# A change to a kernel

A Trainium2 kernel in Tile. Each change is traced through the code before it is run; then its result is given, and at the end why.

## The inputs

From the reference program:

~~~python
D_MODEL = 1024
BATCH = 1
SEQ = 256
DEPTH = 2
CHUNK = 64
N_A = DEPTH // 2
N_B = DEPTH - N_A
N_DENSE = (DEPTH + 1) // 2
N_MOE = DEPTH // 2
GMLP_CHUNK = 128
A_FFN = 6 * D_MODEL
A_HALF = A_FFN // 2
A_GROUPS = 8
A_GROUP_DIM = A_HALF // A_GROUPS
B_HEAD_DIM = 64
B_HEADS = D_MODEL // B_HEAD_DIM
Q_BLOCK = 128
D_FF = ((8 * D_MODEL // 3 + 255) // 256) * 256
N_EXPERTS = 8
TOP_K = 2
D_EXPERT = 7 * D_MODEL // 2
RMS_EPS = 1e-6
NEG_INF = -1e30
kernel_name = "yoco_gmlp_fox_moe_trunk"
_drawn_inputs = setup_inputs
def setup_inputs(seed: int = 0) -> dict:
    key = jax.random.key(seed)
    ks = jax.random.split(key, 24)
    def dense(k, shape, fan_in, s=1.0):
        return jax.random.normal(k, shape, jnp.float32) * (s * fan_in ** -0.5)
    def gain(k, shape):
        return 1.0 + 0.02 * jax.random.normal(k, shape, jnp.float32)
    return {
        "x": jax.random.normal(ks[0], (BATCH, SEQ, D_MODEL), jnp.float32),
        "a_norm_g": gain(ks[1], (N_A, D_MODEL)),
        "a_w_in": dense(ks[2], (N_A, D_MODEL, A_FFN), D_MODEL),
        "a_v_norm_g": gain(ks[3], (N_A, A_HALF)),
        "a_w_spatial": dense(ks[4], (N_A, A_GROUPS, GMLP_CHUNK, GMLP_CHUNK), GMLP_CHUNK, 0.5),
        "a_b_spatial": 1.0 + 0.1 * jax.random.normal(ks[5], (N_A, A_GROUPS, GMLP_CHUNK), jnp.float32),
        "a_w_out": dense(ks[6], (N_A, A_HALF, D_MODEL), A_HALF),
        "f_norm_g": gain(ks[7], (N_DENSE, D_MODEL)),
        "f_w_in": dense(ks[8], (N_DENSE, D_MODEL, 2 * D_FF), D_MODEL),
        "f_w_out": dense(ks[9], (N_DENSE, D_FF, D_MODEL), D_FF),
        "kv_norm_g": gain(ks[10], (D_MODEL,)),
        "kv_w": dense(ks[11], (D_MODEL, 2 * D_MODEL + B_HEADS), D_MODEL),
        "kv_b_f": 4.0 + 0.1 * jax.random.normal(ks[12], (B_HEADS,), jnp.float32),
        "k_norm_g": gain(ks[13], (B_HEAD_DIM,)),
        "b_norm_g": gain(ks[14], (N_B, D_MODEL)),
        "b_w_in": dense(ks[15], (N_B, D_MODEL, 2 * D_MODEL), D_MODEL),
        "q_norm_g": gain(ks[16], (N_B, B_HEAD_DIM)),
        "b_w_out": dense(ks[17], (N_B, D_MODEL, D_MODEL), D_MODEL),
        "m_norm_g": gain(ks[18], (N_MOE, D_MODEL)),
        "m_w_router": dense(ks[19], (N_MOE, D_MODEL, N_EXPERTS), D_MODEL),
        "m_w_in": dense(ks[20], (N_MOE, N_EXPERTS, D_MODEL, 2 * D_EXPERT), D_MODEL),
        "m_w_out": dense(ks[21], (N_MOE, N_EXPERTS, D_EXPERT, D_MODEL), D_EXPERT),
    }
def setup_inputs(seed=0):
    import zlib
    import numpy as np
    out = dict(_drawn_inputs(seed))
    spreads = {}
    factors = {'a_v_norm_g': 3.438,
     'kv_norm_g': 8.0,
     'kv_b_f': 3.807,
     'k_norm_g': 5.066,
     'b_norm_g': 4.507,
     'q_norm_g': 8.0,
     'm_norm_g': 2.68}
    for name, (base, spread) in spreads.items():
        noise = np.random.default_rng([zlib.crc32(name.encode()), seed]).standard_normal(out[name].shape)
        drawn = base * np.exp(spread * noise) if base else spread * noise
        out[name] = __import__('jax').numpy.asarray(drawn.astype(out[name].dtype))
    for name, factor in factors.items():
        out[name] = (out[name] * factor).astype(out[name].dtype)
    return out
~~~

## The kernel

This version passes the check below. Parts that the changes do not touch are left out, as marked.

~~~python
from contextlib import ExitStack
import numpy as np
import concourse.bacc as bacc
import concourse.bass as bass
import concourse.tile as tile
from concourse import mybir
from concourse._compat import with_exitstack
from concourse.bass_utils import run_bass_kernel_spmd
from concourse.masks import make_identity
F32 = mybir.dt.float32
F32R = mybir.dt.float32r
BF16 = mybir.dt.bfloat16
# ... lines 13 to 16 left out
AX = mybir.AxisListType
P = 128
D = 1024
KT = D // P
T = 256
TT = T // P
A_HALF = 3072
GD = 384
# ... lines 25 to 27 left out
NH = 16
HD = 64
# ... lines 30 to 34 left out
HE = HD + 2
BIG = TT * NH * HE
UNIT = 2048
HALF = 1024
N_BIG = 14
N_PARTS = 6
MAGIC = float(0x5F3759DF)
class Stream:
    def __init__(self, nc, big, parts_pool, units, depth):
        self.nc, self.big, self.pool, self.units = nc, big, parts_pool, units
        self.raw, self.parts = [], []
        self.low = nc.vector
        self.next = self.col = 0
        self.set_depth(depth)
    def set_depth(self, depth):
        self.depth = depth
        self.fill()
    def fill(self):
        while len(self.raw) < self.depth and self.next < len(self.units):
            u = self.units[self.next]
            self.next += 1
            if callable(u):
                u()
                continue
            f = u.shape[1]
            t = self.big.tile([P, BIG], F32, name="w_raw", tag="big")
            self.nc.sync.dma_start(t[:, :f], u)
            self.raw.append((t, f))
    def split(self):
        rest = self.split_high()
        return bool(rest and rest())
    def split_high(self):
        if not self.raw:
            return None
        t, f = self.raw[0]
        n = f if f <= HALF else f // 2
        src = t[:, self.col : self.col + n]
        hi = self.pool.tile([P, HALF], F32R, name="w_hi", tag="hi")
        lo = self.pool.tile([P, HALF], F32R, name="w_lo", tag="lo")
        self.nc.scalar.copy(hi[:, :n], src)
        self.parts.append((hi[:, :n], lo[:, :n]))
        self.col += n
        done = self.col == f
# ... lines 78 to 86 stand in the diff
    def ahead(self, held=0, limit=N_PARTS):
        while len(self.parts) < min(N_PARTS - held, limit) and self.split():
            pass
    def take(self, held=0, limit=N_PARTS):
        self.ahead(held + 1 if self.parts else held, limit)
        return self.parts.pop(0)
    def take_one(self):
# ... lines 94 to 99 stand in the diff
    ctx.enter_context(tc.manual_schedule())
    PS = bass.MemoryType.PSUM
    const = ctx.enter_context(tc.tile_pool(name="const", bufs=1))
    bigp = ctx.enter_context(tc.tile_pool(name="bigp", bufs=N_BIG))
# ... lines 104 to 109 stand in the diff
    ps_acc = ctx.enter_context(tc.tile_pool(name="psacc", bufs=4, space=PS))
    def mm_bank():
        return ps_mm.tile([P, 512], F32, name="mm", tag="mm")
    def aux_bank():
        return ps_aux.tile([P, 512], F32, name="aux", tag="aux")
    def acc_bank():
        return ps_acc.tile([P, 512], F32, name="acc", tag="acc")
    def big(dt, name):
        return bigp.tile([P, BIG], dt, name=name, tag="big")
    def bigT(dt, name):
# ... lines 120 to 122 left out
    def tok(t):
        return slice(t * P, (t + 1) * P)
# ... lines 125 to 128 left out
    side = []
    def pop_side(n=1):
        for _ in range(n):
            if side:
                side.pop(0)()
    gain = {}
    def gain_tile():
        return gains.tile([P, D], F32, name="gain", tag="gain")
# ... lines 137 to 140 left out
    h = const.tile([P, TT, D], F32, name="h")
# ... lines 142 to 147 left out
    pa = ga.enter_context(tc.tile_pool(name="pa", bufs=1))
    pb = ga.enter_context(tc.tile_pool(name="pb", bufs=2))
    def load_group(g):
        def go():
            gvs[g] = pb.tile([P, GD], F32, name="gv", tag="gv", bufs=1)
            nc.sync.dma_start(gvs[g], a["a_gv"][g * GD : (g + 1) * GD].partition_broadcast(P))
            wsps[g] = pb.tile([P, P], F32, name="wsp", tag="wsp", bufs=1)
            nc.sync.dma_start(wsps[g], a["a_sp"][g])
        return go
    units = []
    units += [a["a_in"][8, 0][:, : 2 * GD], a["a_in"][8, 0][:, 2 * GD :]]
    units += [lambda: nc.sync.dma_start(h[:, 1, :], a["x"][P:T, :]), a["a_in"][8, 1]]
    for c in range(9, 16):
        units += [a["a_in"][c, 0], a["a_in"][c, 1]]
    units += [load_group(0)]
    for g in range(NG + 1):
        if g < NG:
            units += [a["a_in"][g, 0], a["a_in"][g, 1]]
            if g == NG - 3:
                units += [lambda: load_gain("f_g")]
        if g > 0:
            units += [a["a_out2"][g - 1], a["a_out1"][g - 1]]
    for c in range(NF + 1):
        if c < NF:
            units += [a["f_in"][c, 0], a["f_in"][c, 1]]
        if c > 0:
            units += [a["f_out"][c - 1]]
    units += [a["kv_in"][c, hf] for c in (0, 1) for hf in (0, 1)]
    units += [a["q_in"][c, hf] for c in (0, 1) for hf in (0, 1)]
    units += [a["kv_in"][2, hf] for hf in (0, 1)]
# ... lines 178 to 194 stand in the diff
    wr = const.tile([P, KT * NE], F32, name="wr")
    wr2 = const.tile([P, KT, 2 * NE], F32R, name="wr2")
    def count_up(shape, pattern, base, step, name):
        t = const.tile(shape, F32, name=name)
        nc.gpsimd.iota(t, pattern, base=base, channel_multiplier=step, allow_small_or_imprecise_dtypes=True)
        return t
    iota_e = count_up([P, NE], [[1, NE]], 0, 0, "iota_e")
    iota_1 = count_up([P, T], [[1, T]], 1, 0, "iota_1")
    number = count_up([P, TT], [[P, TT]], 1, 1, "number")
    strict = const.tile([P, P], BF16, name="strict")
# ... lines 205 to 208 left out
    def router_weights():
        nc.gpsimd.dma_start(wr, a["wr"])
        wr3 = wr.rearrange("p (k n) -> p k n", k=KT)
        nc.scalar.copy(wr2[:, :, :NE], wr3)
        nc.vector.tensor_sub(wr2[:, :, NE:], wr3, wr2[:, :, :NE].bitcast(F32))
    def rsqrt(y, ss, scale, steps=False):
# ... lines 215 to 217 left out
        todo = [
            lambda: nc.vector.tensor_scalar(v, ss, scale, EPS, ALU.mult, ALU.add),
            lambda: nc.vector.tensor_scalar(y.bitcast(I32), v.bitcast(I32), -0.5, MAGIC, ALU.mult, ALU.add),
# ... lines 221 to 224 left out
        def newton(c):
            nc.vector.scalar_tensor_tensor(y[:, c], t[:, c], 1.5, y[:, c], ALU.add, ALU.mult)
        for _ in range(3):
            if n > TT:
                todo += [
                    lambda: nc.vector.tensor_mul(t, y, y),
                    lambda: nc.vector.tensor_mul(t, v, t),
                    lambda: newton(slice(0, n)),
                ]
            else:
                todo += [lambda i=i, f=f: f(slice(i, i + 1)) for f in (square_, newton) for i in range(n)]
# ... lines 236 to 242 left out
    def square(t, room=None):
        sq = xn_tile() if room is None else room
        nc.scalar.activation(sq, h[:, t, :], AF.Square, accum_out=ssh[:, t : t + 1])
    def times_gain(xn, t, b, g):
        cs = slice(b * 512, (b + 1) * 512)
        nc.vector.tensor_mul(xn[:, cs], h[:, t, cs], g[:, cs])
    def xn_tile():
        return xnp.tile([P, D], F32, name="xn", tag="xn")
    def normed(t, r, g):
        xn = xn_tile()
        nc.vector.scalar_tensor_tensor(xn, h[:, t, :], r[:, t : t + 1], g, ALU.mult, ALU.mult)
        return xn
    def to_T_half(xn, t, x, b):
        pt = aux_bank().rearrange("p (k n) -> p k n", k=4)
        for k in range(4):
            nc.tensor.transpose(pt[:, k], xn[:, (4 * b + k) * P : (4 * b + k + 1) * P], ident)
        oh = x[0][:, 4 * b : 4 * b + 4, tok(t)]
        ol = x[1][:, 4 * b : 4 * b + 4, tok(t)]
        nc.scalar.copy(oh, pt)
        nc.vector.tensor_sub(ol, pt, oh.bitcast(F32))
    def to_T(xn, t, x):
        for b in range(2):
            to_T_half(xn, t, x, b)
# ... lines 266 to 271 left out
    def natural(bank, x, n, evac, mid=None):
        ps = [bank() for _ in range(TT)]
        for q in range(4):
# ... lines 275 to 279 left out
            if mid is not None and q == 1:
                mid()
            pop_side()
        ws.ahead(1)
        for t in range(TT):
            evac(t, ps[t][:, :n])
    def some_k(ps, x, n, w, t, k0, k1):
        for k in range(k0, k1):
            if k // 2 == len(w):
                w.append(ws.take_one())
            c = k % 2 * n
            mm3(ps[t][:, :n], at(x, k, t), cols(w[k // 2], c, c + n), k == 0, k == KT - 1)
    def natural_first(bank, x, n, evac, halves):
        ps = [bank() for _ in range(TT)]
# ... lines 294 to 299 left out
        ws.ahead(4)
        some_k(ps, x, n, w, 1, 0, 8)
        ws.ahead(1)
        for t in range(TT):
            evac(t, ps[t][:, :n])
    def last_out(part, w, acc, g, x, also=None):
        xn = [xn_tile() for _ in range(TT)]
        def add(t, b):
            hs = h[:, t, b * 512 : (b + 1) * 512]
            nc.vector.tensor_add(hs, hs, acc[t][b])
            times_gain(xn[t], t, b, g)
        for b in range(2):
            for k in w:
                part(k, w[k], 0, b)
            add(0, b)
        for k in w:
            part(k, w[k], 1, 0)
        to_T(xn[0], 0, x)
        add(1, 0)
        ws.split()
        if also is not None:
            also(xn[0], 0)
        for k in w:
            part(k, w[k], 1, 1)
        add(1, 1)
        return [lambda b=b: to_T_half(xn[1], 1, x, b) for b in range(2)], xn[1]
# ... lines 326 to 330 left out
    nothing = acc_bank()
    nc.vector.memset(zeros, 0.0)
    idle()
    def first_norm(t):
        pts = []
        for b in range(2):
            pts.append(aux_bank().rearrange("p (k n) -> p k n", k=4))
# ... lines 338 to 340 left out
        ks = [slice(4 * b, 4 * b + 4) for b in range(2)]
        def hi(b):
            nc.scalar.copy(x[0][:, ks[b], tok(t)], xg[:, ks[b]])
        def lo(b, eng):
            eng.tensor_sub(x[1][:, ks[b], tok(t)], xg[:, ks[b]], x[0][:, ks[b], tok(t)].bitcast(F32))
        for b in range(2):
            nc.vector.tensor_mul(xg[:, ks[b]], pts[b], g_a[:, ks[b], None].to_broadcast([P, 4, P]))
        hi(0)
        lo(0, nc.vector)
        if t == 0:
            idle()
            ws.split()
# ... lines 353 to 358 stand in the diff
    def vcol(t, c):
        o = ((c % 2) * TT + t) * GD
        return vbig[c // 2][:, o : o + GD]
    ssv = pa.tile([P, TT, NG], F32, name="ssv")
    rstd = None
    def norms():
        nonlocal rstd
        rstd = small.tile([P, TT], F32, name="rstd", tag="rstd")
        rsqrt(rstd, ssh, 1.0 / D)
    def warm(func):
        nc.scalar.activation(spare, spare, func)
    def evac_v(c):
        def go(t, ps):
            nc.scalar.activation(vcol(t, c), ps, AF.Gelu, scale=rstd[:, t : t + 1])
            junk = pb.tile([P, GD], F32, name="junk", tag="junk")
# ... lines 374 to 377 left out
    ps, w = [mm_bank() for _ in range(TT)], []
# ... lines 379 to 390 left out
    warm(AF.Gelu)
    ws.ahead(1)
    for t in range(TT):
        evac_v(0)(t, ps[t][:, :GD])
    for c in range(1, NG):
        natural(mm_bank if c % 2 == 0 else acc_bank, x, GD, evac_v(c))
    ss = pa.tile([P, TT], F32, name="ssum")
    rv = pa.tile([P, TT], F32, name="rv")
    nc.vector.tensor_reduce(ss, ssv, AX.X, ALU.add)
    rsqrt(rv, ss, 1.0 / A_HALF)
    yT = {}
    def out_a(g, k, w, t, bs=(0, 1)):
        for b in bs:
            mm3(acc[t][b], at(yT[g], k, t), cols(w, b * 512, (b + 1) * 512), g == 0 and k == 0, g == NG - 1 and k == 2)
    ready = {}
    def prepare(g):
        if g == NG:
            return
        wsp, gv = wsps.pop(g), gvs.pop(g)
        nc.vector.memset(wsp[64:128, 0:64], 0.0)
        todo = [(wsp, pb.tile([P, P], F32R, name="wsh", tag="wsh"), pb.tile([P, P], F32R, name="wsl", tag="wsl"))]
        v2 = big(F32R, "vs")
        for t in range(TT):
            vn = pb.tile([P, GD], F32, name="vn", tag="junk")
            nc.vector.scalar_tensor_tensor(vn, vcol(t, g), rv[:, t : t + 1], gv, ALU.mult, ALU.mult)
            todo.append((vn, *(v2[:, (2 * t + i) * GD : (2 * t + i + 1) * GD] for i in range(2))))
        for src, hi, _ in todo:
            nc.scalar.copy(hi, src)
        for src, hi, lo in todo:
            nc.vector.tensor_sub(lo, src, hi.bitcast(F32))
# ... lines 421 to 424 left out
    def gated(g):
        ut, sp = [], []
        def evac(t, ps):
            u = pb.tile([P, GD], F32, name="u", tag="u")
            nc.scalar.activation(u, ps, AF.Gelu, scale=rstd[:, t : t + 1])
            ut.append(u)
        natural(mm_bank if g else acc_bank, x, GD, evac)
        wsg, *vs = ready.pop(g)
        for t in range(TT):
            sp.append(aux_bank()[:, :GD])
            mm3(sp[t], wsg, vs[t], True, True)
        for t in range(TT):
            nc.vector.scalar_tensor_tensor(ut[t], sp[t], bs[:, g : g + 1], ut[t], ALU.add, ALU.mult)
        return ut
    def transposed_a(g, ys):
        y2 = big(F32R, "y")[:, : 6 * T].rearrange("p (i k n) -> p i k n", i=2, k=3)
        yT[g] = y2[:, 0], y2[:, 1]
        for t in range(TT):
            pt = aux_bank()[:, : 3 * P].rearrange("p (k n) -> p k n", k=3)
# ... lines 444 to 446 left out
            nc.scalar.copy(oh, pt)
            nc.vector.tensor_sub(ol, pt, oh.bitcast(F32))
    first = gated(0)
    side += [lambda: None, lambda: transposed_a(0, first), lambda: prepare(1)]
    for g in range(1, NG):
        ys = gated(g)
        prepare(g + 1)
        if g == 1:
            acc = [[acc_bank() for _ in range(2)] for _ in range(TT)]
# ... lines 456 to 458 left out
                out_a(g - 1, k, w, t)
            if k == 0:
                transposed_a(g, ys)
    x = pairT("xf")
    w = {k: ws.take(held=k) for k in range(3)}
    ws.ahead(3)
    halves, _ = last_out(lambda k, w, t, b: out_a(NG - 1, k, w, t, (b,)), w, acc, gain["f_g"], x)
    load_gain("kv_g")
    ga.close()
# ... lines 468 to 475 stand in the diff
        return g
    gT = {}
    def out_f(c, k, w, t, bs=(0, 1)):
        for b in bs:
            mm3(acc[t][b], at(gT[c], k, t), cols(w, b * 512, (b + 1) * 512), c == 0 and k == 0, c == NF - 1 and k == 1)
    def transposed_f(c, gs):
        gT[c] = (
            pb.tile([P, 2, T], F32R, name="gh", tag="gh"),
            pb.tile([P, 2, T], F32R, name="gl", tag="gl"),
        )
        pt = aux_bank().rearrange("p (k n) -> p k n", k=2)
        for t in range(TT):
            for k in range(2):
                nc.tensor.transpose(pt[:, k, tok(t)], gs[t][:, k * P : (k + 1) * P], ident)
        nc.scalar.copy(gT[c][0], pt)
        nc.vector.tensor_sub(gT[c][1], pt, gT[c][0].bitcast(F32))
    prev = []
    for c in range(NF):
        cur = []
        def evac(t, ps):
            cur.append(swiglu_gate(pb, ps, rstd[:, t : t + 1]))
        if c == 0:
            warm(AF.Silu)
            natural_first(acc_bank, x, 512, evac, [halves[0], lambda: [halves[1](), square(0), square(1), norms()]])
        else:
            natural(mm_bank, x, 512, evac, lambda: transposed_f(c - 1, prev))
            if c == 1:
                acc = [[acc_bank() for _ in range(2)] for _ in range(TT)]
# ... lines 504 to 509 left out
        prev = cur
        if c == NF - 3:
            ws.set_depth(4)
    w = {k: ws.take(held=k) for k in range(2)}
    ws.ahead(3)
    x = pairT("xkv")
    halves, _ = last_out(lambda k, w, t, b: out_f(NF - 1, k, w, t, (b,)), w, acc, gain["kv_g"], x)
    load_gain("b_g")
    gf.close()
    gb = ExitStack()
    pa = gb.enter_context(tc.tile_pool(name="ba", bufs=1))
    pb = gb.enter_context(tc.tile_pool(name="bb", bufs=2))
    p3 = gb.enter_context(tc.tile_pool(name="bc", bufs=3))
# ... lines 523 to 528 stand in the diff
    nc.gpsimd.dma_start(gq, a["q_g"].partition_broadcast(P))
    nc.gpsimd.dma_start(bf, a["b_f"].partition_broadcast(P))
    u01 = pa.tile([P, TT, T], F32, name="u01")
    nc.gpsimd.memset(u01, 1.0)
    for t in range(TT):
        nc.gpsimd.affine_select(
            u01[:, t, :], u01[:, t, :], [[1, T]], ALU.is_ge, 0.0, base=-t * P, channel_multiplier=-1
        )
    mask = pa.tile([P, 3 * P], F32, name="mask")
    nc.gpsimd.memset(mask, 0.0)
# ... lines 539 to 541 left out
    wfh = pa.tile([P, KT, NH], F32R, name="wfh")
    wfl = pa.tile([P, KT, NH], F32R, name="wfl")
    def into(dst, c, scaled):
        def go(t, ps):
            o = dst(t, c)
            ps = ps.rearrange("p (h d) -> p h d", d=HD)
            if scaled:
                nc.scalar.activation(o, ps, AF.Copy, scale=rstd[:, t : t + 1])
            else:
                nc.scalar.copy(o, ps)
        return go
    def head_norm(x, gain_, name):
        ss = pa.tile([P, TT * NH], F32, name=name + "ss")
        r = pa.tile([P, TT * NH], F32, name=name + "r")
        shape = [P, NH, HD]
        def heads(t):
            return x[:, t, :, 0:HD]
        def squares(t):
            sq = xnp.tile([P, D], F32, name="hsq", tag="xn").rearrange("p (h d) -> p h d", d=HD)
            nc.scalar.activation(sq, heads(t), AF.Square)
            nc.vector.tensor_reduce(ss[:, t * NH : (t + 1) * NH], sq, AX.X, ALU.add)
        def by_rstd(t):
            rt = r[:, t * NH : (t + 1) * NH]
# ... lines 565 to 567 left out
        return (
            [lambda t=t: squares(t) for t in range(TT)]
            + [lambda: rsqrt(r, ss, 1.0 / HD)]
# ... lines 571 to 575 left out
    def part_of(x):
        return lambda t, c: x[:, t, 8 * c : 8 * c + 8, 0:HD]
    def heads_T(x, xT, hd, bank=aux_bank):
        pt = bank().rearrange("p (k n) -> p k n", k=2)
        for k in range(2):
            for t in range(TT):
                nc.tensor.transpose(pt[:HE, k, tok(t)], x[:, t, hd + k, :], ident)
        i = hd % KT
        nc.scalar.copy(xT[hd // KT][:HE, i : i + 2, :], pt[:HE])
# ... lines 585 to 590 left out
    fT = pa.tile([NH, T], F32, name="fT")
    def forget():
        wf3 = wf.rearrange("p (k n) -> p k n", k=KT)
        router_weights()
        nc.scalar.copy(wfh, wf3)
        nc.vector.tensor_sub(wfl, wf3, wfh.bitcast(F32))
        nc.vector.tensor_scalar(gq, gq, -(HD**-0.5), None, op0=ALU.mult)
    def forget_mm():
        pf = aux_bank()[:NH, :T]
# ... lines 600 to 602 left out
    def sm(name):
        return pa.tile([P, TT, NH], F32, name=name)
    z, e1, s1, s2, q1, lf = sm("z"), sm("e1"), sm("s1"), sm("s2"), sm("q1"), sm("lf")
    def forget_z():
        pz = aux_bank()[:, : TT * NH].rearrange("p (t n) -> p t n", t=TT)
        for t in range(TT):
            nc.tensor.transpose(pz[:, t], fT[:, tok(t)], ident[:NH, :NH])
            nc.vector.scalar_tensor_tensor(z[:, t], pz[:, t], rstd[:, t : t + 1], bf, ALU.mult, ALU.add)
        nc.vector.scalar_tensor_tensor(e1, z, -1.0, z, ALU.mult, ALU.max)
        nc.scalar.activation(e1, e1, AF.Exp, scale=-1.0)
    def forget_log():
        nc.vector.tensor_scalar(s1, e1, 2.0, None, op0=ALU.add)
# ... lines 615 to 618 left out
        for n in (13, 11, 9, 7, 5, 3):
            nc.vector.scalar_tensor_tensor(q1, q1, 1.0 / n, s2, ALU.add, ALU.mult)
        nc.vector.scalar_tensor_tensor(q1, q1, 1.0, s1, ALU.add, ALU.mult)
        nc.vector.tensor_scalar(z, z, 0.0, None, op0=ALU.min)
        nc.vector.scalar_tensor_tensor(lf, q1, -2.0, z, ALU.mult, ALU.add)
    def forget_sum():
        pc = aux_bank()[:, : TT * NH].rearrange("p (t n) -> p t n", t=TT)
        nc.tensor.matmul(pc[:, 0], u01[:, 0, 0:P], lf[:, 0], start=True, stop=True)
        for t in range(TT):
            nc.tensor.matmul(pc[:, 1], u01[:, t, P:T], lf[:, t], start=t == 0, stop=t == TT - 1)
        nc.vector.tensor_scalar(qn[:, :, :, HD], pc, -1.0, None, op0=ALU.mult)
        nc.vector.tensor_copy(kn[:, :, :, HD + 1], pc)
    def both(*fs):
        return lambda: [f() for f in fs]
    side += [
# ... lines 634 to 638 left out
    natural(acc_bank, x, 512, into(part_of(kn), 1, True))
    side += head_norm(kn, gk, "k")
    side.insert(2, forget_z)
    side.insert(4, forget_log)
    load_gain("m_g")
    qn = heads("qn")
    nc.gpsimd.memset(qn[:, :, :, HD + 1], 1.0)
    nc.gpsimd.memset(kn[:, :, :, HD], 1.0)
    natural(mm_bank, xb, 512, into(part_of(qn), 0, False))
    side += [forget_sum]
    natural(acc_bank, xb, 512, into(part_of(qn), 1, False))
    ws.set_depth(3)
    kT = [bigT(F32, "kT") for _ in range(2)]
    qpieces = head_norm(qn, gq, "q")
    kpieces = [lambda i=i: heads_T(kn, kT, i) for i in range(0, NH, 2)]
    side += [both(q, *kpieces[i : i + 2]) for q, i in zip(qpieces[:4], range(0, 8, 2))] + qpieces[4:]
    vn = bigN(F32, "vn")
    v_into = [
        into(lambda t, c: vn[:, t, c * 512 : (c + 1) * 512].rearrange("p (h d) -> p h d", d=HD), c, True)
# ... lines 658 to 662 left out
    todo = list(range(0, NH, 2))
    for db in range(KT):
        w = ws.take()
        pg = acc_bank()[:, :T]
# ... lines 667 to 669 left out
        if side:
            pop_side()
        else:
            heads_T(qn, qT, todo.pop(0))
    warm(AF.Exp)
    og = (bigT(F32R, "ogh"), bigT(F32R, "ogl"))
    ws.set_depth(4)
# ... lines 677 to 679 left out
    blocks = ((0, slice(0, P)), (1, slice(P, 3 * P)))
    def scores(hd):
        ps = aux_bank()[:, : 3 * P]
        q, k = (x[hd // KT][:HE, hd % KT] for x in (qT, kT))
        for t, cs in blocks:
            nc.tensor.matmul(ps[:, cs], q[:, tok(t)], k[:, : (t + 1) * P], start=True, stop=True)
        return ps
    def exps(hd, ps):
        pr = ring(hd % 3)
        mx = p3.tile([P, 2], F32, name="mx", tag="mx")
        dn = p3.tile([P, 2], F32, name="dn", tag="dn")
        for t, cs in blocks:
            nc.vector.tensor_tensor_reduce(
                out=pr[:, cs], in0=ps[:, cs], in1=mask[:, cs], scale=1.0, scalar=FAR,
                op0=ALU.add, op1=ALU.min, accum_out=mx[:, t : t + 1],
            )
        for t, cs in blocks:
            nc.scalar.activation(
                pr[:, cs], pr[:, cs], AF.Exp, bias=mx[:, t : t + 1], scale=-1.0, accum_out=dn[:, t : t + 1]
            )
        return pr, dn
    def probs(pr, dn):
        nc.vector.reciprocal(dn, dn)
        for t, cs in blocks:
            nc.vector.tensor_scalar(pr[:, cs], pr[:, cs], dn[:, t : t + 1], None, op0=ALU.mult)
    def probs_T(hd, pr):
        pt = mm_bank()[:, : 3 * P]
        for c in range(3):
            nc.tensor.transpose(pt[:, c * P : (c + 1) * P], pr[:, c * P : (c + 1) * P], ident)
# ... lines 709 to 742 stand in the diff
        for q in range(4):
            w = ws.take()
            for t in range(TT):
                for k2 in range(2):
                    k = 2 * q + k2
                    mm3(ps[t], at(x, k, t), cols(w, k2 * 512, (k2 + 1) * 512), k == 0, k == KT - 1)
                    if k == KT - 1:
                        v_into[1](t, ps[t])
                    yield
    ws.low = nc.gpsimd
    pieces = last_values()
    for st in range(NH - 1):
        attend(st)
        for _ in range(2 if st < 5 else 1):
            next(pieces, None)
        if todo:
            heads_T(qn, qT, todo.pop(0), acc_bank)
    acc = [[acc_bank() for _ in range(2)] for _ in range(TT)]
    def out_b(k, w, t, bs=(0, 1)):
        for b in bs:
            mm3(acc[t][b], at(og, k, t), cols(w, b * 512, (b + 1) * 512), k == 0, k == KT - 1)
    N_LAST = 3
    for k in range(KT - N_LAST):
        if k < 4:
            attend(NH - 1 + k)
        if k == 3:
            ws.low = nc.vector
            ws.set_depth(10)
# ... lines 771 to 774 left out
    ws.ahead(N_LAST)
    xr = pairT("xr")
    xns = {}
    def parts_of(xn, t):
        hi = xnp.tile([P, D], F32R, name="xnh", tag="xn")
        square(t, hi)
        nc.scalar.copy(hi, xn)
        pool, tag = (gains, "gain") if t else (xnp, "xn")
        lo = pool.tile([P, D], F32R, name="xnl", tag=tag)
        nc.vector.tensor_sub(lo, xn, hi.bitcast(F32))
# ... lines 785 to 793 stand in the diff
    slot = pa.tile([P, TT, NE], F32, name="slot")
    info = pa.tile([P, TT, NE, 6], F32R, name="info")
    most = pa.tile([P, 1], I32, name="most")
    l2 = pa.tile([P, TT, 2, NE], F32, name="l2")
    lg = pa.tile([P, TT, NE], F32, name="rlg")
    top = pa.tile([P, TT, 8], F32, name="top")
    idx = pa.tile([P, TT, 8], U32, name="idx")
    idf = pa.tile([P, TT, 8], F32, name="idf")
    ex = pa.tile([P, TT], F32, name="ex")
    p1 = pa.tile([P, TT], F32, name="p1")
# ... lines 804 to 809 stand in the diff
    def chunk0(t, k0, k1):
        some_k(ps0, xr, 512, w, t, k0, k1)
    root = rsqrt(rm, ssh, 1.0 / D, steps=True)
    def pop_root(n):
        for _ in range(min(n, len(root))):
            root.pop(0)()
    chunk0(0, 0, 4)
    to_T_half(xn1, 1, xr, 0)
    ws.split()
# ... lines 819 to 822 left out
    pl = aux_bank()[: 2 * NE, :T]
# ... lines 824 to 826 left out
    lT = pb.tile([P, T], F32, name="lT", tag="put")[: 2 * NE]
    nc.vector.tensor_copy(lT, pl)
    pop_root(3)
    chunk0(1, 0, 2)
    pz = aux_bank()[:, : TT * 2 * NE].rearrange("p (t i n) -> p t i n", t=TT, i=2)
# ... lines 832 to 834 left out
    route = [
        lambda: nc.vector.tensor_copy(l2, pz),
        lambda: nc.vector.tensor_add(lg, l2[:, :, 0], l2[:, :, 1]),
        lambda: [nc.vector.max(top[:, t], lg[:, t]) for t in range(TT)],
        lambda: [nc.vector.max_index(idx[:, t], top[:, t], lg[:, t]) for t in range(TT)],
        lambda: nc.vector.tensor_copy(idf, idx),
    ]
    for f in route:
        f()
        pop_root(1)
    for t in range(TT):
# ... lines 846 to 851 stand in the diff
    nc.tensor.matmul(pp[:, 1], ones, chosen[:, 0], start=True, stop=False)
    nc.tensor.matmul(pp[:, 1], strict, chosen[:, 1], start=False, stop=True)
    pn = aux_bank()[:, :NE]
    for t in range(TT):
# ... lines 856 to 861 stand in the diff
            info[:, :, :, 3], rm[:, :, None].to_broadcast([P, TT, NE]), info[:, :, :, 1].bitcast(F32)
        )
        nc.gpsimd.tensor_copy(info[:, :, :, 4], number[:, :, None].to_broadcast([P, TT, NE]))
        nc.gpsimd.tensor_scalar(p1, ex, 1.0, None, op0=ALU.add)
        nc.vector.reciprocal(p1, p1)
        nc.gpsimd.tensor_mul(p2, ex, p1)
        nc.gpsimd.tensor_sub(gate, chosen, o1)
        nc.gpsimd.tensor_mul(gate, gate, p2[:, :, None].to_broadcast([P, TT, NE]))
        nc.gpsimd.tensor_mul(o1, o1, p1[:, :, None].to_broadcast([P, TT, NE]))
        nc.gpsimd.tensor_add(gate, gate, o1)
        nc.gpsimd.tensor_copy(info[:, :, :, 0], gate)
# ... lines 873 to 884 stand in the diff
        def choose(p):
            pick[p] = pb.tile([P, TT, 2, P], F32R, name="pick", tag="pick", bufs=1)
            for t in range(TT):
                for r in range(2):
# ... lines 889 to 895 stand in the diff
            for k2 in range(2):
                i = 0
                for t in range(TT):
                    for x in xns[t]:
                        lhs = x[:, (k + k2) * P : (k + k2 + 1) * P]
                        nc.tensor.matmul(ps[:, k2], lhs, rhs[t], start=i == 0, stop=i == 3)
                        i += 1
            gh, gl = (g[:, k : k + 2] for g in xgs[p])
            nc.scalar.copy(gh, ps)
            nc.vector.tensor_sub(gl, ps, gh.bitcast(F32))
        def slot_info(e):
            ps = aux_bank()[:, :6]
            for t in range(TT):
                nc.tensor.matmul(ps, pick[e // 2][:, t, e % 2], info[:, t, e], start=t == 0, stop=t == TT - 1)
            si = pb.tile([P, 6], F32, name="si", tag="si")
            slot_gate[e] = pb.tile([P, 2], F32, name="sg", tag="sg")
            put[e] = pb.tile([P, T], F32R, name="put", tag="put")
# ... lines 913 to 918 stand in the diff
            nc.scalar.copy(gh, pt)
# ... lines 920 to 927 stand in the diff
            return in_parts(pt)
        def weighted(e, acc, b):
            r = slot_gate[e][:, 0:1]
            if b == 0:
                ym[e] = big(F32R, "ym")
            yh, yl = (ym[e][:, i * 512 : (i + 1) * 512] for i in (b, 2 + b))
            nc.scalar.activation(yh, acc[b], AF.Copy, scale=r)
            nc.vector.scalar_tensor_tensor(yl, acc[b], r, yh.bitcast(F32), ALU.mult, ALU.subtract)
            ys[e, b] = yh, yl
        def scatter(e, b, t, final):
            cs = slice(b * 512, (b + 1) * 512)
            ps = mm_bank() if final and b else aux_bank()
            for i, y in enumerate(ys[e, b]):
                nc.tensor.matmul(ps, put[e][:, tok(t)], y, start=i == 0, stop=i == 1)
            nc.vector.tensor_add(h[:, t, cs], h[:, t, cs], ps)
            if final:
                nc.sync.dma_start(out[tok(t), cs], h[:, t, cs])
        def leave(e, acc, final):
            return [lambda b=b: weighted(e, acc, b) for b in range(2)] + [
                lambda b=b, t=t: scatter(e, b, t, final) for b in range(2) for t in range(TT)
            ]
        def out_m(e, j, acc, g):
            last = j == NJ - 1
            w = [ws.take(held=1 if k == 1 and last else 0) if last else None for k in range(2)]
            order = [(k, b) for b in range(2) for k in range(2)] if last else [(k, b) for k in range(2) for b in range(2)]
            for k, b in order:
                if w[k] is None:
                    w[k] = ws.take()
# ... lines 956 to 969 stand in the diff
                for t in range(TT):
                    rhs = pick[0][:, t].rearrange("p r n -> p (r n)")
                    for i in range(2):
                        lhs = first[t][i][:, k * P : (k + 1) * P]
                        nc.tensor.matmul(pt[:, k], lhs, rhs, start=t + i == 0, stop=t + i == 2)
# ... lines 975 to 994 stand in the diff
            e, j = divmod(s, NJ)
            if j == 0:
                acc = [acc_bank() for _ in range(2)]
            ps = acc_bank() if s == 1 and before else mm_bank()
# ... lines 999 to 1004 stand in the diff
                    side.append(lambda p=p: choose(p))
                    side.extend(lambda p=p, k=k: gather(p, k) for k in range(0, KT, 2))
                side.append(lambda e=e: slot_info(e + 1))
            final = s == NE * NJ - 1
            for q in range(4):
                w = ws.take(limit=4 if final else N_PARTS)
                for k2 in range(2):
# ... lines 1012 to 1031 stand in the diff
        gT = transposed_m(prev[3])
        while side:
            pop_side()
        out_m(*prev[:3], gT)
        for f in leave(prev[0], prev[2], True):
            f()
# ... lines 1038 to 1044 stand in the diff
    aps = {}
    for name, x in arrays.items():
        aps[name] = nc.dram_tensor("in_" + name, x.shape, mybir.dt.from_np(x.dtype), kind="ExternalInput").ap()
    out = nc.dram_tensor("out", (T, D), F32, kind="ExternalOutput").ap()
    with tile.TileContext(nc) as tc:
        trunk(tc, aps, out)
    r = run_bass_kernel_spmd(nc, [{"in_" + n: x for n, x in arrays.items()}], core_ids=[0])
    return r.results[0]["out"].reshape(1, T, D)
def layouts(inputs):
    i = {n: np.asarray(x) for n, x in inputs.items()}
# ... lines 1055 to 1062 left out
    def rows(w, k):
        return c(w.reshape(-1, k, P, D).transpose(0, 2, 1, 3)).reshape(-1, P, k * D)
    o = {}
    o["x"] = c(i["x"].reshape(T, D))
# ... lines 1067 to 1069 left out
    o["a_g"] = c(i["a_norm_g"].reshape(KT, P).T)
    o["a_in"] = k_chunks(i["a_w_in"][0], 16, GD)
    ao = rows(i["a_w_out"][0], 3)
    o["a_out2"], o["a_out1"] = c(ao[:, :, : 2 * D]), c(ao[:, :, 2 * D :])
    o["a_sp"] = c(i["a_w_spatial"][0].transpose(0, 2, 1))
    o["a_bs"] = c(i["a_b_spatial"][0].T)
# ... lines 1076 to 1078 left out
    o["kv_in"] = k_chunks(kv[:, : 2 * D], 4, 512)
    o["wf"] = c(kv[:, 2 * D :].reshape(KT, P, NH).transpose(1, 0, 2)).reshape(P, KT * NH)
    o["b_f"] = c(i["kv_b_f"].reshape(NH))
    bw = i["b_w_in"][0]
    o["q_in"] = k_chunks(bw[:, :D], 2, 512)
    gw = bw[:, D:].reshape(KT, P, 4, 2, P).transpose(2, 1, 3, 0, 4)
# ... lines 1085 to 1088 left out
    o["m_out"] = rows(i["m_w_out"][0], 2).reshape(NE, NJ, P, UNIT)
    return o
~~~

## The check

Each version is built for the chip and then run in the instruction-level simulator with its race detector on. The run must end, and the outputs must be finite and agree with the reference within bounds. A version can fail by a data race, a semaphore race, a deadlock, NaN or inf, wrong values, a read of memory that it has not written, or a refusal by the build. The simulator fills memory that was never written with NaN and refuses most reads of bytes that still belong to an earlier tile. Tile gives a tile its slot at its first write; tiles of one tag take their slots in the order in which the code first writes them, while other ready work may be reordered; a deadlock over slots is found when the kernel is built.

## Change 1, to the kernel above

~~~diff
--- before.py
+++ after.py
@@ -78,9 +78,9 @@
         if done:
             self.raw.pop(0)
             self.col = 0
-        def rest():
-            self.low.tensor_sub(lo[:, :n], src, hi[:, :n].bitcast(F32))
-            if done:
+        def rest(low=None, fill=True):
+            (low or self.low).tensor_sub(lo[:, :n], src, hi[:, :n].bitcast(F32))
+            if done and fill:
                 self.fill()
             return True
         return rest
@@ -94,6 +94,8 @@
         if not self.parts:
             self.split()
         return self.parts.pop(0)
+def phase(nc, pool, size):
+    nc.gpsimd.memset(pool.tile([P, size // 4], F32, name="phase"), 0.0)
 @with_exitstack
 def trunk(ctx: ExitStack, tc: tile.TileContext, a, out):
     nc = tc.nc
@@ -104,6 +106,8 @@
     parts_pool = ctx.enter_context(tc.tile_pool(name="parts", bufs=N_PARTS))
     gains = ctx.enter_context(tc.tile_pool(name="gains", bufs=1))
     small = ctx.enter_context(tc.tile_pool(name="small", bufs=2))
+    pads = ctx.enter_context(tc.tile_pool(name="pads", bufs=1))
+    phase(nc, pads, 64)
     xnp = ctx.enter_context(tc.tile_pool(name="xnp", bufs=4))
     ps_mm = ctx.enter_context(tc.tile_pool(name="psmm", bufs=2, space=PS))
     ps_aux = ctx.enter_context(tc.tile_pool(name="psaux", bufs=2, space=PS))
@@ -178,17 +182,19 @@
     units += [a["gate_in"][u] for u in range(4)]
     units += [a["kv_in"][3, hf] for hf in (0, 1)]
     units += [a["b_out"][u] for u in range(4)]
-    def moe_units():
+    def moe_units(dense_first):
         r = []
         for s in range(NE * NJ):
             e, j = divmod(s, NJ)
             r += [a["m_in"][e, j, 0], a["m_in"][e, j, 1]]
-            if s > 0:
+            if dense_first and s == 2:
+                r += [a["m_out"][0, 0]]
+            if s > (1 if dense_first else 0):
                 r += [a["m_out"][(s - 1) // NJ, (s - 1) % NJ]]
         last = a["m_out"][NE - 1, NJ - 1]
         r += [last[:, :HALF], last[:, HALF:]]
         return r
-    units += moe_units()
+    units += moe_units(True)
     ws = Stream(nc, bigp, parts_pool, units, 6)
     ident = const.tile([P, P], F32, name="ident")
     make_identity(nc, ident)
@@ -353,6 +359,7 @@
         hi(1)
         lo(1, nc.gpsimd)
     first_norm(0)
+    phase(nc, pa, 96)
     bs = pa.tile([P, NG], F32, name="bs")
     nc.gpsimd.dma_start(bs, a["a_bs"])
     vbig = [big(F32, "v") for _ in range(4)]
@@ -468,8 +475,9 @@
     ws.set_depth(8)
     gf = ExitStack()
     pb = gf.enter_context(tc.tile_pool(name="fb", bufs=2))
-    def swiglu_gate(pool, ps, r):
-        s = pool.tile([P, 256], F32, name="silu", tag="silu", bufs=1)
+    def swiglu_gate(pool, ps, r, s=None):
+        if s is None:
+            s = pool.tile([P, 256], F32, name="silu", tag="silu", bufs=1)
         g = pool.tile([P, 256], F32, name="glu", tag="glu")
         nc.scalar.activation(s, ps[:, 0:256], AF.Silu, scale=r)
         nc.vector.scalar_tensor_tensor(g, ps[:, 256:512], r, s, ALU.mult, ALU.mult)
@@ -523,6 +531,7 @@
     gk = pa.tile([P, HD], F32, name="gk")
     gq = pa.tile([P, HD], F32, name="gq")
     bf = pa.tile([P, NH], F32, name="bf")
+    phase(nc, pa, 64)
     wf = pa.tile([P, KT * NH], F32, name="wf")
     nc.gpsimd.dma_start(wf, a["wf"])
     nc.gpsimd.dma_start(gk, a["k_g"].partition_broadcast(P))
@@ -709,34 +718,33 @@
         pT = ring(3 + hd % 2)
         nc.scalar.copy(pT, pt)
         return pT
-    def values(hd, pT, po):
-        r = hd % 2
-        o = po[r * HD : (r + 1) * HD, :T]
-        hs = slice(hd * HD, (hd + 1) * HD)
-        nc.tensor.matmul(o, vn[:, 0, hs], pT[:, 0:T], start=True, stop=False)
-        nc.tensor.matmul(o[:, P:T], vn[:, 1, hs], pT[:, T : 3 * P], start=False, stop=True)
+    def values(i, po):
+        pT = [pTs.pop(2 * i + r) for r in range(2)]
+        for t, cs in ((0, slice(0, T)), (1, slice(T, 3 * P))):
+            for r in range(2):
+                hs = slice((2 * i + r) * HD, (2 * i + r + 1) * HD)
+                o = po[r * HD : (r + 1) * HD, t * P : T]
+                nc.tensor.matmul(o, vn[:, t, hs], pT[r][:, cs], start=t == 0, stop=t == 1, skip_group_check=True)
     def gated_values(i, po):
         o1 = pb.tile([P, T], F32, name="o1", tag="o1")
         nc.vector.tensor_mul(o1, po[:, :T], gateT[:, i, :])
         nc.gpsimd.tensor_copy(og[0][:, i, :], o1)
         nc.gpsimd.tensor_sub(og[1][:, i, :], o1, og[0][:, i, :].bitcast(F32))
     prs, pTs = {}, {}
-    po = None
     def attend(st):
-        nonlocal po
         if st < NH:
             ps = scores(st)
+        pair = 0 <= st - 3 < NH and st % 2 == 0
+        if pair:
+            po = acc_bank() if st < NH - 1 else aux_bank()
+            values((st - 3) // 2, po)
         if 0 <= st - 2 < NH:
             pTs[st - 2] = probs_T(st - 2, prs.pop(st - 2)[0])
-        if 0 <= st - 3 < NH:
-            if st % 2 == 1:
-                po = acc_bank() if st < NH - 1 else aux_bank()
-            values(st - 3, pTs.pop(st - 3), po)
         if st < NH:
             prs[st] = exps(st, ps)
         if 0 <= st - 1 < NH:
             probs(*prs[st - 1])
-        if 0 <= st - 3 < NH and st % 2 == 0:
+        if pair:
             gated_values((st - 3) // 2, po)
     def last_values():
         ps = [acc_bank() for _ in range(TT)]
@@ -785,9 +793,10 @@
         xns[t] = hi, lo
     _, xn1 = last_out(lambda k, w, t, b: out_b(k, w, t, (b,)), w, acc, gain["m_g"], xr, parts_of)
     gb.close()
-    ws.set_depth(12)
+    ws.set_depth(11)
     pa = ctx.enter_context(tc.tile_pool(name="ma", bufs=1))
     pb = ctx.enter_context(tc.tile_pool(name="mb", bufs=2))
+    phase(nc, pa, 64)
     gate = pa.tile([P, TT, NE], F32, name="gate")
     o1 = pa.tile([P, TT, NE], F32, name="o1m")
     chosen = pa.tile([P, TT, NE], BF16, name="chosen")
@@ -804,6 +813,7 @@
     p2 = pa.tile([P, TT], F32, name="p2")
     mostf = pa.tile([P, 1], F32, name="mostf")
     rm = pa.tile([P, TT], F32, name="rm")
+    rms = pa.tile([P, TT, 2], F32R, name="rms")
     nc.gpsimd.memset(info.bitcast(F32), 0.0)
     w = []
     ps0 = [mm_bank() for _ in range(TT)]
@@ -846,6 +856,7 @@
         nc.vector.tensor_scalar(o1[:, t], iota_e, idf[:, t, 0:1], None, op0=ALU.is_equal)
     for t in range(TT):
         nc.vector.scalar_tensor_tensor(chosen[:, t], iota_e, idf[:, t, 1:2], o1[:, t], ALU.is_equal, ALU.add)
+    pop_root(len(root))
     lows = [ws.split_high() for _ in range(4)]
     pp = aux_bank()[:, : TT * NE].rearrange("p (t n) -> p t n", t=TT)
     nc.tensor.matmul(pp[:, 0], strict, chosen[:, 0], start=True, stop=True)
@@ -856,6 +867,12 @@
         nc.tensor.matmul(pn, ones, chosen[:, t], start=t == 0, stop=t == TT - 1)
     chunk0(1, 6, 8)
     nc.vector.scalar_tensor_tensor(slot, pp, 1.0, chosen, ALU.add, ALU.mult)
+    nc.vector.tensor_sub(ex, top[:, :, 1], top[:, :, 0])
+    nc.vector.tensor_mul(ex, ex, rm)
+    nc.scalar.activation(ex, ex, AF.Exp)
+    warm(AF.Silu)
+    nc.vector.tensor_copy(rms[:, :, 0], rm)
+    nc.vector.tensor_sub(rms[:, :, 1], rm, rms[:, :, 0].bitcast(F32))
     def weigh():
         nc.gpsimd.tensor_copy(info[:, :, :, 1], rm[:, :, None].to_broadcast([P, TT, NE]))
         nc.gpsimd.tensor_sub(
@@ -873,12 +890,6 @@
         nc.gpsimd.tensor_sub(info[:, :, :, 2], gate, info[:, :, :, 0].bitcast(F32))
         nc.vector.tensor_reduce(mostf, pn, AX.X, ALU.max)
         nc.vector.tensor_copy(most, mostf)
-    def root_and_ex():
-        pop_root(len(root))
-        nc.vector.tensor_sub(ex, top[:, :, 1], top[:, :, 0])
-        nc.vector.tensor_mul(ex, ex, rm)
-        nc.scalar.activation(ex, ex, AF.Exp)
-        warm(AF.Silu)
     def experts(ws, base, before):
         slots = iota_1[:, base : base + P]
         pick, xgs, slot_gate, put, ys, ym, first = {}, {}, {}, {}, {}, {}, {}
@@ -889,7 +900,7 @@
                     e = 2 * p + r
                     nc.vector.tensor_scalar(pick[p][:, t, r], slots, slot[:, t, e : e + 1], None, op0=ALU.is_equal)
         def gather(p, k, bank=aux_bank):
-            if k == 0:
+            if p not in xgs:
                 xgs[p] = pairT("xg")
             ps = bank().rearrange("p (k n) -> p k n", k=2)
             rhs = [pick[p][:, t].rearrange("p r n -> p (r n)") for t in range(TT)]
@@ -913,6 +924,12 @@
             nc.vector.tensor_copy(si, ps)
             nc.vector.tensor_add(slot_gate[e], si[:, 0:2], si[:, 2:4])
             nc.vector.tensor_scalar(put[e], iota_1, si[:, 4:5], None, op0=ALU.is_equal)
+        def slot_rms():
+            ps = aux_bank()[:, :2]
+            for t in range(TT):
+                nc.tensor.matmul(ps, pick[0][:, t, 0], rms[:, t], start=t == 0, stop=t == TT - 1)
+            slot_gate[0] = pb.tile([P, 2], F32, name="sg", tag="sg")
+            nc.vector.tensor_reduce(slot_gate[0][:, 1:2], ps, AX.X, ALU.add)
         def in_parts(pt):
             gh = pb.tile([P, 2, P], F32R, name="mgh", tag="mgh")
             gl = pb.tile([P, 2, P], F32R, name="mgl", tag="mgl")
@@ -920,8 +937,6 @@
             nc.vector.tensor_sub(gl, pt, gh.bitcast(F32))
             return gh, gl
         def transposed_m(g):
-            if callable(g):
-                return g()
             pt = aux_bank()[:, : 2 * P].rearrange("p (k n) -> p k n", k=2)
             for k in range(2):
                 nc.tensor.transpose(pt[:, k], g[:, k * P : (k + 1) * P], ident)
@@ -956,14 +971,14 @@
                 mm3(acc[b], (g[0][:, k], g[1][:, k]), cols(w[k], b * 512, (b + 1) * 512), j == 0 and k == 0, last and k == 1)
                 if b == 1 and not last:
                     pop_side()
-        def first_g(t):
-            if t == 0:
-                first["g"] = xnp.tile([P, D], F32R, name="g0", tag="xn")
-            g = swiglu_gate(pb, ps0[t], rm[:, t : t + 1])
-            gh, gl = (first["g"][:, (2 * t + i) * 256 : (2 * t + i + 1) * 256] for i in range(2))
-            nc.scalar.copy(gh, g)
-            nc.vector.tensor_sub(gl, g, gh.bitcast(F32))
-            first[t] = gh, gl
+        def first_g():
+            room = xnp.tile([P, D], F32R, name="g0", tag="xn")
+            gs = [swiglu_gate(pb, ps0[t], rm[:, t : t + 1], pb.tile([P, T], F32, name="silu2", tag="put")) for t in range(TT)]
+            for t in range(TT):
+                first[t] = [room[:, (2 * t + i) * 256 : (2 * t + i + 1) * 256] for i in range(2)]
+                nc.scalar.copy(first[t][0], gs[t])
+            for t in range(TT):
+                nc.vector.tensor_sub(first[t][1], gs[t], first[t][0].bitcast(F32))
         def first_rows():
             pt = aux_bank().rearrange("p (k n) -> p k n", k=2)
             for k in range(2):
@@ -975,20 +990,19 @@
             return in_parts(pt[:, :, :P])
         choose(0)
         prev = None
+        if before:
+            lows.pop(0)()
+            lows.pop(0)(nc.gpsimd, fill=False)
         for k in range(0, KT, 2):
             gather(0, k, acc_bank)
-            if before and k in (0, 4):
-                lows.pop(0)()
-            if before and k == 2:
-                root_and_ex()
         if before:
+            ws.fill()
             lows.pop(0)()
-            for t in range(TT):
-                first_g(t)
             lows.pop(0)()
+            before()
+            first_g()
             ws.ahead()
             acc = [acc_bank() for _ in range(2)]
-            prev = (0, 0, acc, first_rows)
         else:
             slot_info(0)
         for s in range(1 if before else 0, NE * NJ):
@@ -999,6 +1013,8 @@
             cs = slice((e % 2) * P, (e % 2 + 1) * P)
             if s == 3 and before:
                 ws.set_depth(9)
+            if s == 3 and before:
+                side.append(lambda: slot_info(0))
             if j == 3 and e < NE - 1:
                 if e % 2 == 1:
                     p = e // 2 + 1
@@ -1012,20 +1028,19 @@
                     k = 2 * q + k2
                     x = tuple(g[:, k, cs] for g in xgs[e // 2])
                     mm3(ps, x, cols(w, k2 * 512, (k2 + 1) * 512), k == 0, k == KT - 1)
-                if q == (3 if s == 1 and before else 1) and prev is not None:
+                if q == 0 and s == 2 and before:
+                    gT0 = first_rows()
+                if q == 1 and prev is not None:
                     gT = transposed_m(prev[3])
-                    if before and s == 1:
-                        before()
                 if q == 3:
                     pop_side()
             if s == 1 and before:
+                slot_rms()
+            g = swiglu_gate(pb, ps, slot_gate[e][:, 1:2])
+            if s == 2 and before:
+                out_m(0, 0, acc, gT0)
+            if prev is not None:
                 out_m(*prev[:3], gT)
-                ws.ahead(1)
-                slot_info(0)
-            g = swiglu_gate(pb, ps, slot_gate[e][:, 1:2])
-            if prev is not None:
-                if s > 1 or not before:
-                    out_m(*prev[:3], gT)
                 if prev[1] == NJ - 1:
                     side[0:0] = leave(prev[0], prev[2], False)
             prev = (e, j, acc, g)
@@ -1038,7 +1053,7 @@
     experts(ws, 0, weigh)
     count = nc.values_load(most[0:1, 0:1], min_val=0, max_val=T)
     with tc.If(count > P):
-        experts(Stream(nc, bigp, parts_pool, moe_units(), 4), P, None)
+        experts(Stream(nc, bigp, parts_pool, moe_units(False), 4), P, None)
 def kernel(**inputs):
     arrays = layouts(inputs)
     nc = bacc.Bacc("TRN2", target_bir_lowering=False, num_devices=1)
~~~

### Trace

1. Diff in order.
- `rest(low=None, fill=True)`: engine and refill become choices; touches tags `lo` and `big`.
- `phase`: a GpSimd memset of an unread tile, used in pools `pads`, both `pa` pools before the last, and the `ma` pool.
- `moe_units(dense_first)`: reorders the weight units.
- `swiglu_gate(..., s)`: the silu tile may be supplied.
- `values`/`attend`: heads handled in pairs; `acc`/`aux` banks, `pTs`, `skip_group_check`.
- `set_depth(11)` for 12; new `rms`; root, `ex`, `warm` moved before the gathers.
- `slot_rms`, `first_g`, `first_rows`, `before()`, `slot_info(0)` and `out_m(0, 0, ...)` moved or added.

2. `phase`. The tiles hold 16, 24, 16 and 16 floats per partition, and nothing reads them. The memset is SBUF-only on GpSimd, legal. In reused pool space Tile orders it after the earlier tiles. Total space cannot be formed, because const lines are left out; the growth is 64 to 160 bytes in any phase, plus 32 bytes for `rms`.

3. Attention trips. `pair = 0 <= st - 3 < NH and st % 2 == 0` gives st = 4, 6, ..., 18. At st=4, `values(0, po)` pops `pTs[0]` (written at st=2) and `pTs[1]` (st=3). At st=10, i=3 pops heads 6 and 7, written at st=8 and 9. At st=18, i=7 pops 14 and 15, written at st=16 and 17; the calls run to `attend(NH - 1 + k)` with k=3, which is 18. Does `probs_T` overwrite a ring slot too early? At st=4 head 2 goes into `ring(3)`, after `values` has read head 0 there in code order, and Tile tracks that write-after-read. No head is missed.

4. PSUM bits in `values`. Order: t=0 r=0 writes partitions 0-63, columns 0-255, start; t=0 r=1 writes 64-127, start; t=1 r=0 adds columns 128-255 on 0-63; t=1 r=1 likewise. Does the second start clear the first head's bits? The Trainium skill's PSUM page says a first matmul clears its bank only over the 32-partition quadrants it writes, and that groups in different quadrants are independent. Head r=0 owns quadrants 0-1, r=1 quadrants 2-3, so the t=1 adds find their bits set. The operands match the removed code: `cs` is 0:256 with `vn[:, 0]`, then 256:384 with `vn[:, 1]`. Both matmuls are column tiles of one row tile, which the page allows in one bank. `skip_group_check` turns off a check on interleaving; its definition is not printed.

5. Banks. `po` is taken from `acc` for st = 4..14 and from `aux` for 16 and 18, where `scores` no longer runs. `acc` holds 2 for `last_values`, 1 for `po`, 1 for `heads_T`: four. `po` dies within its own `attend`. `og[:, i]` is complete at st=2i+4: `out_b(4)` needs st=12, and `out_b(7)` needs 18, which comes at k=3 of the loop.

6. Weight order. With `dense_first` the units run in(0), in(1), in(2), out(0), out(1), in(3), out(2). Consumption: `chunk0` takes in(0); s=1 takes the four parts of in(1), and `prev` is None, so no `out_m`; s=2 takes in(2), then `out_m(0, 0, acc, gT0)`, then `out_m(*prev[:3], gT)` with prev j=1; s=3 takes in(3), then out(2). Last: the two halves of out(13) of expert 7 as before. The second stream uses `moe_units(False)` with in(0), in(1), out(0); its loop starts at s=0 and its s==2 branch needs `before`. The orders agree. The start flag `j == 0 and k == 0` falls on the first `out_m` into `acc`.

7. Split halves. `lows` holds four rests for the two units of in(1): the second and fourth are done. Now `lows[0]` on Vector, `lows[1](nc.gpsimd, fill=False)`, four gathers, `ws.fill()`, then `lows[2]`, `lows[3]`. First writes of `lo` stay 0, 1, 2, 3. All operands are SBUF, so GpSimd may do the subtraction. Could `lo` slots 2 and 3 be stuck? At most they wait for `w` parts last read by `chunk0(1, 6, 8)`, which stands before them on PE.

8. Slots of `big`, 14 in all. With 11 raw (two of them inside `lows`) and the pair `xr`, 13 are taken. `xg` is first written in the gather: one spare slot, one from `xr`, whose last reader `chunk0(1, 6, 8)` is earlier. Then `ws.fill()` raises `raw` from 9 to 11: held are 9, the unit of `lows[2:4]`, and `xg` 2, which is 12; `lows[1]` has freed the first unit and `xr` is gone, so 2 slots exist. `lows[3]` then fills nothing. After that 11 + 2 = 13. From s=3 the depth is 9, leaving room for `ym` and the next `xg`. No cyclic wait.

9. `rms`. Vector copies `rm` into column 0 and the remainder into column 1, after `pop_root(len(root))`. `slot_rms` multiplies `pick[0][:, t, 0]` by `rms[:, t]`, both F32R, into [P, 2], and `tensor_reduce` with one PSUM input sums hi and lo into `slot_gate[0][:, 1:2]`. Is column 0 read unwritten? At s=1 and s=2 only `slot_gate[e][:, 1:2]` is read. `slot_info(0)` is appended at s=3 and popped at q=3, ahead of that trip's gate, and writes both columns of a new tile. `slot_info(1)` is popped in `out_m(0, 2)`; it takes the third `sg`, and the `slot_rms` tile's last reader is the s=2 gate. `weighted(0)` comes after s=13.

10. `first_g`. The two `silu2` tiles share tag `put` (bufs 2, [P, 256]) with `lT`, whose reader is the transpose before routing. Both `glu` slots hold `gs`; the next `glu`, at s=1, waits for the subtractions already issued. `room` needs an `xn` slot beside hi0, lo0 and hi1: four of four. `ps0` in `mm` is released here, and s=1 uses `acc`, s=2 `mm`. At s=2 `gT0` and `gT` occupy both `mgh`/`mgl` slots; the next pair, at s=3, follows both `out_m` calls. `pick[0]` is replaced only by `choose(1)`, appended at s=17.

11. `before()`. `pn` sits in one `aux` bank until `weigh` reduces it; the gathers use `acc_bank`, and `slot_rms` and `first_rows` come after. `ex` is Exp'd before `weigh` reads it on GpSimd. `info` is written before `slot_info` at s=3. `transposed_m` no longer receives a callable, since `prev[3]` is always a tile.

12. Weighing. No fault has been followed to a failure. The riskiest new access is the interleaved accumulation in one bank, closed by `o = po[r * HD : (r + 1) * HD, t * P : T]`, which keeps the heads in separate quadrants; next comes the early `ws.fill()`, closed by the slot count of 14. What remains open is unprinted space and the keyword's handling. The forecast is a pass.

Verdict before the run: it passes the check (chance of passing: 87 in 100).

### Result

The version passed the check. It also gave the right result on a Trainium2 chip.

## Why change 1 passed

A near version deadlocked:

~~~text
DeadlockException: Deadlock detected!
Tile xgl_5371 (needed by I-5382, InstTensorTensor from kernel.py::916) is waiting for a slot of tag 'big' of pool 'bigp' (bufs=14); all of that tag's slots are held by w_raw_5048, w_raw_5050, w_raw_5052, w_raw_5054, w_raw_5056, w_raw_5058, w_raw_5064, w_raw_5098, w_raw_5159, w_raw_5180, w_raw_5182, w_raw_5365, w_raw_5367, xgh_5370.
Tile acc_5453 (needed by I-5454, InstMatmult from kernel.py::130) is waiting for a slot of tag 'acc' (without tag= or offset=, a tile's tag is its name) of pool 'psacc' (bufs=4); all of that tag's slots are held by acc_5372, acc_5383, acc_5394, acc_5405.
[cut]
~~~

From that version to this one:

~~~diff
--- before.py
+++ after.py
@@ -794,8 +794,8 @@
     _, xn1 = last_out(lambda k, w, t, b: out_b(k, w, t, (b,)), w, acc, gain["m_g"], xr, parts_of)
     gb.close()
-    ws.set_depth(12)
+    ws.set_depth(11)
     pa = ctx.enter_context(tc.tile_pool(name="ma", bufs=1))
     pb = ctx.enter_context(tc.tile_pool(name="mb", bufs=2))
-    phase(nc, pa, 96)
+    phase(nc, pa, 64)
     gate = pa.tile([P, TT, NE], F32, name="gate")
     o1 = pa.tile([P, TT, NE], F32, name="o1m")
~~~

Expert 0's first gather is a tight point for the 14 `big` slots (`N_BIG = 14`), and `ws.set_depth(11)` keeps it within them. In the near version `xgl_5371` found the tag held by 13 `w_raw` tiles plus `xgh_5370`.

The four `split_high()` calls pop two raw units and leave their refills to the `rest` closures. `w_raw_5365` and `w_raw_5367` are numbered just before `xgh_5370`, so likely `lows.pop(0)()` ended a unit and refilled two before the gather. At depth 12 that gives 12 queued units, one popped unit still owed to later `lows`, and two `xg` tiles: 15 for 14 slots. The `lows` call that would release the popped unit is written after the gathers, on Vector like the blocked `tensor_sub(gl, ps, ...)`, so nothing could free a slot. At depth 11 the sum is 11 + 1 + 2 = 14.

`acc_5453` is likely a follow-on: its four holders are likely the four gathers' banks, the oldest kept by the blocked subtraction. The `phase` size in the same hunk does not touch `big`.

The rule, from the code and the message: under `tc.manual_schedule()`, where what would free a slot is written behind the blocked first write on the same engine, queued units, popped units not yet fully split, the tag's other live tiles and the tiles first written next must fit the tag's slots. The chip run passed as well.

The trace in hindsight. The forecast was right. Step 8 decided it by counting `big` slots, but on a wrong alignment.

Step 7 is false, likely: "the second and fourth are done". The tile numbers in the message point to the first and third, so the first call refills and `fill=False` on the second changes nothing.

Step 8 is false with it: "held are 9, the unit of `lows[2:4]`, and `xg` 2, which is 12". At the gather it is 11 + 1 + 2 = 14, with no spare. By its own count depth 12 holds 13 there and would not have blocked.

Two more sentences likely fall with the same alignment. Step 7's "four rests for the two units of in(1)" would span three units, the fourth rest being the first half of a unit still queued. Step 8's "`ws.fill()` raises `raw` from 9 to 11" would not happen, because the first `lows` call has already refilled the queue, so the early `ws.fill()` that step 12 weighs adds nothing.

Where the splits stand depends on lines left out, so both steps rested on a guess. The pass settles the open doubts on space and `skip_group_check`.

To carry over. When a prefetch depth changes or refills are deferred around a new first write of the same tag, count slots at that write for both possible half-unit alignments, including units popped from the queue but not yet released.
